# A change to a kernel

A Trainium2 kernel in Tile. Each change is traced through the code before it is run; then its result is given, and at the end why.

## The inputs

From the reference program:

~~~python
D_MODEL = 1024
BATCH = 1
SEQ = 512
DEPTH = 2
PLE_DIM = 256
D_FF = 2816
N_MIXERS = 2
CONV_KERNEL = 31
HEAD_DIM = 64
N_HEADS = D_MODEL // HEAD_DIM
N_KV_GROUPS = 4
HEADS_PER_GROUP = N_HEADS // N_KV_GROUPS
Q_DIM = N_HEADS * HEAD_DIM
KV_DIM = N_KV_GROUPS * HEAD_DIM
NSA_IN = Q_DIM + 6 * KV_DIM + 3 * N_HEADS
CMP_LEN = 32
CMP_STRIDE = 16
CMP_HIDDEN = 256
SEL_BLOCK = 64
N_SELECT = 16
WINDOW = 512
N_BUCKETS = 32
MAX_EXACT = 16
MAX_DISTANCE = 2048
Q_BLOCK = 128
SEL_Q_CHUNK = 32
RMS_EPS = 1e-6
LN_EPS = 1e-5
FORCE_SCORE = 1e9
kernel_name = "hybrid_conformer_conv_nsa_macaron_trunk"
~~~

The reference program's inputs, by name, type and shape:

~~~text
x: float32 [1, 512, 1024]
p: float32 [2, 1, 512, 256]
rel_bias: float32 [32, 16]
ffn1_norm: float32 [2, 1024]
ffn1_w_gate: float32 [2, 1024, 2816]
ffn1_w_up: float32 [2, 1024, 2816]
ffn1_w_down: float32 [2, 2816, 1024]
mix_norm: float32 [2, 1024]
ffn2_norm: float32 [2, 1024]
ffn2_w_gate: float32 [2, 1024, 2816]
ffn2_w_up: float32 [2, 1024, 2816]
ffn2_w_down: float32 [2, 2816, 1024]
ple_norm: float32 [2, 1024]
ple_w_gate: float32 [2, 1024, 1024]
ple_w_in: float32 [2, 256, 1024]
conv_w_pw1: float32 [1, 1024, 2048]
conv_b_pw1: float32 [1, 2048]
conv_w_dw: float32 [1, 31, 1024]
conv_b_dw: float32 [1, 1024]
conv_ln_g: float32 [1, 1024]
conv_ln_b: float32 [1, 1024]
conv_w_pw2: float32 [1, 1024, 1024]
conv_b_pw2: float32 [1, 1024]
nsa_w_in: float32 [1, 1024, 2608]
nsa_cmp_pos_k: float32 [1, 32, 64]
nsa_cmp_pos_v: float32 [1, 32, 64]
nsa_cmp_wk1: float32 [1, 2048, 256]
nsa_cmp_wk2: float32 [1, 256, 64]
nsa_cmp_wv1: float32 [1, 2048, 256]
nsa_cmp_wv2: float32 [1, 256, 64]
nsa_w_out: float32 [1, 1024, 1024]
final_norm: float32 [1024]
~~~

## The kernel

This version passes the check below. Parts that the changes do not touch are left out, as marked.

~~~python
import math
from contextlib import ExitStack
import numpy as np
import concourse.bass as bass
import concourse.tile as tile
from concourse import mybir
from concourse._compat import with_exitstack
F32 = mybir.dt.float32
F32R = mybir.dt.float32r
I32 = mybir.dt.int32
AF = mybir.ActivationFunctionType
OP = mybir.AluOpType
PSUM = bass.MemoryType.PSUM
DRAM = bass.MemoryType.DRAM
S, D, DFF, PLE, L = 512, 1024, 2816, 256, 2
KD, FT = D // 128, DFF // 128
TAPS = 31
CONV_ON = ("dve", "dve", "pool", "dve", "dve", "pool", "pe", "pe")
PARTS = (range(0, 12), range(12, 22))
HU = 1024
NSLOT = 24
EB = 10
SC_TO = 0.7
G, HPG, HD, KV, QD = 4, 4, 64, 256, 1024
NC = 31
def plan():
    units, kinds = [[]], ["s"]
    place = {}
    def put(key, rows, cols, kind="s"):
        w = sum(b - a for a, b in cols)
        used = sum(x[2] for x in units[-1])
        if used + w > HU or kinds[-1] != kind:
            units.append([])
            kinds.append(kind)
            used = 0
        place[key] = (len(units) - 1, used, w)
        units[-1].append((key, used, w, rows, cols))
    def ffn(n, i):
        for fs in PARTS:
            for f in fs:
                for nm in ("gate", "up"):
                    for k in range(KD):
                        put((f"ffn{n}_w_{nm}", i, k, f), k, ((f * 128, f * 128 + 128),))
            for m in range(KD):
                for f in fs:
                    put((f"ffn{n}_w_down", i, f, m), f, ((m * 128, m * 128 + 128),))
    def full(name, i, kk, ms):
        for m in ms:
            for k in range(kk):
                put((name, i, k, m), k, ((m * 128, m * 128 + 128),))
    def conv(i):
        for c in range(KD):
            for o in (c, c + KD):
                for k in range(KD):
                    put(("conv_w_pw1", i, k, o), k, ((o * 128, o * 128 + 128),))
        for c in range(KD):
            if CONV_ON[c] == "pe":
                for j in range(TAPS):
                    put(("dw", i, j, c), (c, j), ((0, 128),), "d")
        for z in range(L):
            for m in range(KD):
                for k in range(PLE // 128):
                    put(("ple_w_in", z, k, m), k, ((m * 128, m * 128 + 128),))
        for ms in (range(0, 4), range(4, 8)):
            for k in range(KD):
                for m in ms:
                    put(("conv_w_pw2", i, k, m), k, ((m * 128, m * 128 + 128),))
    def nsa():
        def proj(tag, *cols):
            for k in range(KD):
                put(("nsa_w_in", 0, k, tag), k, cols)
        kv = lambda j, g: (QD + j * KV + g * HD, QD + j * KV + g * HD + HD)
        for j in (0, 1):
            for gp in (0, 1):
                proj(("c", j, gp), (QD + j * KV + gp * 128, QD + j * KV + gp * 128 + 128))
        def group(g):
            proj(("k", g), kv(2, g), kv(4, g))
            for pr in range(2):
                o = (g * 2 + pr) * 128
                proj(("q", g, pr), (o, o + 128))
            proj(("v", g), kv(3, g), kv(5, g))
        group(0)
        proj("gates", (QD + 6 * KV, QD + 6 * KV + 48))
        for c in ("k", "v"):
            for kk in range(16):
                for mh in range(2):
                    put((f"nsa_cmp_w{c}1", 0, kk, mh), kk, ((mh * 128, mh * 128 + 128),), "r")
            for mh in range(2):
                put((f"nsa_cmp_w{c}2", 0, mh), mh, ((0, 64), (0, 64)), "r")
        for g in range(1, G):
            group(g)
        for m in range(KD):
            for k in range(4):
                put(("nsa_w_out", 0, k, m), k, ((m * 128, m * 128 + 128),))
        for ms in (range(0, 4), range(4, 8)):
            for k, m in [(k, m) for k in range(4, 8) for m in ms] if ms[0] == 0 else [(k, m) for m in ms for k in range(4, 8)]:
                put(("nsa_w_out", 0, k, m), k, ((m * 128, m * 128 + 128),))
    for i in range(L):
        ffn(1, i)
        if i == 0:
            conv(0)
        else:
            nsa()
        ffn(2, i)
        full("ple_w_gate", i, KD, range(KD))
    return units, kinds, place
UNITS, KINDS, PLACE = plan()
SMALL = {}
# ... lines 109 to 113 left out
NSMALL = _n
class Kern:
    def __init__(self, ctx, tc, aps):
        self.ctx, self.tc, self.nc = ctx, tc, tc.nc
        self.a = aps
        pool = lambda name, **kw: ctx.enter_context(tc.tile_pool(name=name, **kw))
# ... lines 120 to 124 left out
        self.dpool = pool("dram", bufs=1, space=DRAM)
# ... lines 126 to 129 left out
    def slot(self, dt=F32, w=512):
        self.uid += 1
        t = self.spool.tile([128, 512], dt, name=f"s{self.uid}", tag="s", bufs=NSLOT)
        return t
    def tmp(self, dt=F32):
        return self.ptile("t", self.tb, dt=dt)
    def ptile(self, tag, n, w=512, dt=F32):
        self.uid += 1
        return self.phase.tile([128, w], dt, name=f"{tag}{self.uid}", tag=tag, bufs=n)
    def bank(self):
        self.uid += 1
        return self.ppool.tile([128, 512], F32, name=f"b{self.uid}", tag="b", bufs=8)
    def _load(self, j):
        if KINDS[j] == "r":
            return
        t = self.wpool.tile([128, HU], F32, name=f"raw{j}", tag="raw", bufs=self.RAWB)
# ... lines 146 to 158 left out
    def _split(self, j):
        w = sum(x[2] for x in UNITS[j])
        if KINDS[j] == "r":
            t = self.wpool.tile([128, HU], F32, name=f"wr{j}", tag="wh", bufs=self.HLB)
# ... lines 163 to 166 left out
        h = self.wpool.tile([128, HU], F32R, name=f"wh{j}", tag="wh", bufs=self.HLB)
        l = self.wpool.tile([128, HU], F32R, name=f"wl{j}", tag="wl", bufs=self.HLB)
# ... lines 169 to 171 left out
    def ahead(self, j):
# ... lines 173 to 178 left out
        while self.next_raw < min(self.next_split + self.RAWB, len(UNITS)):
            self._load(self.next_raw)
            self.next_raw += 1
    def block(self, key):
        j, o, w = PLACE[key]
        self.ahead(j + self.HLB - 1)
        h, l = self.hl[j]
        return h[:, o:o + w], l[:, o:o + w]
    def mm3(self, out, st, mv, start, stop):
        mm = self.nc.tensor.matmul
        (sh, sl), (mh, ml) = st, mv
        mm(out, sh, mh, start=start, stop=False)
        mm(out, sh, ml, start=False, stop=False)
        mm(out, sl, mh, start=False, stop=stop)
    def col(self, name, i):
        o, _ = SMALL[name]
        return self.small[:, o + i:o + i + 1]
    def load_consts(self):
        nc = self.nc
        self.xs = []
        for k in range(KD):
            t = self.slot()
            nc.sync.dma_start(t, self.a["xT"][k * 128:k * 128 + 128, :])
            self.xs.append(t)
        self.small = self.cpool.tile([128, NSMALL], F32, name="small")
        nc.scalar.dma_start(self.small, self.a["small"])
        self.ident = self.cpool.tile([128, 128], F32, name="ident")
        nc.scalar.dma_start(self.ident, self.a["ident"])
        self.ones = self.cpool.tile([128, 128], F32, name="ones")
        nc.vector.memset(self.ones, 1.0)
        self.dw = self.cpool.tile([128, KD, TAPS], F32, name="dw")
        nc.scalar.dma_start(self.dw, self.a["dw"])
    def prep_start(self, name, i):
        self.gname, self.gi = name, i
        self.nXH, self.nXL = [None] * KD, [None] * KD
        self.acc = None
        self.R = None
    def prep(self, k):
        nc = self.nc
        x = self.xs[k]
        if self.gname != "final_norm":
            g = self.col(self.gname, self.gi * KD + k)
            h, l = (self.ptile("px", 16, dt=F32R) if self.gname == "ple_norm" else self.slot(F32R) for _ in range(2))
            nc.scalar.activation(h, x, AF.Copy, scale=g)
            nc.vector.scalar_tensor_tensor(l, x, g, h.bitcast(F32), op0=OP.mult, op1=OP.subtract)
            self.nXH[k], self.nXL[k] = h, l
        if k == 0:
            self.acc = self.cpool.tile([128, 512], F32, name=f"acc{self.uid}", tag="acc", bufs=1)
            nc.scalar.activation(self.acc, x, AF.Square)
        else:
            sq = self.tmp()
            nc.scalar.activation(sq, x, AF.Square)
            nc.vector.tensor_tensor(self.acc, self.acc, sq, op=OP.add)
        if k == KD - 1:
            self.X = list(zip(self.nXH, self.nXL))
    def rsqrt(self, v, n, tag):
        nc = self.nc
        y = self.tiny.tile([128, n], F32, name="y" + tag, tag="y" + tag)
        i = self.tiny.tile([128, n], I32, name="i" + tag, tag="i" + tag)
        t = self.tiny.tile([128, n], F32, name="t" + tag, tag="t" + tag)
        nc.vector.tensor_scalar(i, v.bitcast(I32), 1, None, op0=OP.logical_shift_right)
        nc.vector.tensor_scalar(y.bitcast(I32), i, -1, 0x5f3759df, op0=OP.mult, op1=OP.add)
        for _ in range(3):
            nc.vector.tensor_tensor(t, y, y, op=OP.mult)
            nc.vector.scalar_tensor_tensor(t, t, -0.5, v, op0=OP.mult, op1=OP.mult)
            nc.vector.scalar_tensor_tensor(y, t, 1.5, y, op0=OP.add, op1=OP.mult)
        return y
    def token_sums(self, acc, scale, eps):
        nc = self.nc
        p = self.bank()
        for k, t in enumerate(acc):
            nc.tensor.matmul(p, self.ones, t, start=k == 0, stop=k == len(acc) - 1)
        v = self.tiny.tile([128, 4], F32, name="v", tag="v")
        junk = self.cpool.tile([128, 128], F32, name="junk", tag="junk", bufs=2)
        for q in range(4):
            nc.vector.tensor_tensor_reduce(out=junk, in0=p[:, q * 128:q * 128 + 128], in1=self.ident, scale=1.0,
                                           scalar=0.0, op0=OP.mult, op1=OP.add, accum_out=v[:, q:q + 1])
        nc.vector.tensor_scalar(v, v, scale, eps, op0=OP.mult, op1=OP.add)
        return v
    def spread(self, r):
        nc = self.nc
        p = self.bank()
        for q in range(4):
            nc.tensor.transpose(p[:, q * 128:q * 128 + 128], r[:, q:q + 1].to_broadcast([128, 128]), self.ident)
        R = self.cpool.tile([128, 512], F32, name="R", tag="R", bufs=1)
        nc.scalar.activation(R, p, AF.Copy)
        return R
    def rfin(self, acc):
        v = self.token_sums([acc], 1.0 / D, 1e-6)
        r = self.rsqrt(v, 4, "r")
        yield
        self.R = self.spread(r)
        yield
    def ffn(self, n, i, nxt):
        nc = self.nc
        X = self.X
        g, u, d = (f"ffn{n}_w_{s}" for s in ("gate", "up", "down"))
        fin = self.rfin(self.acc)
        for pi, fs in enumerate(PARTS):
            hid = {}
            def finish(f, pg, pu):
                R = self.R
                gr, ur = self.tmp(), self.tmp()
                nc.vector.tensor_tensor(gr, pg, R, op=OP.mult)
                nc.scalar.activation(gr, gr, AF.Silu)
                nc.vector.tensor_tensor(ur, pu, R, op=OP.mult)
                nc.vector.tensor_tensor(ur, ur, gr, op=OP.mult)
                h, l = self.ptile("hid", 24, dt=F32R), self.ptile("hid", 24, dt=F32R)
                nc.scalar.activation(h, ur, AF.Copy)
                nc.vector.tensor_tensor(l, ur, h.bitcast(F32), op=OP.subtract)
                hid[f] = (h, l)
            for f in fs:
# ... lines 291 to 305 left out
                finish(f, pg, pu)
            last = pi == len(PARTS) - 1
            if last:
                self.prep_start(*nxt)
            for m in range(KD):
                p = self.bank()
                for f in fs:
                    self.mm3(p, self.block((d, i, f, m)), hid[f], f == fs[0], f == fs[-1])
                nc.vector.scalar_tensor_tensor(self.xs[m], p, 0.5, self.xs[m], op0=OP.mult, op1=OP.add)
                if last:
                    self.prep(m)
    def z_tiles(self):
        nc = self.nc
        self.zd = [self.dpool.tile([D, S], F32, name=f"z{i}") for i in range(L)]
        for i in range(L):
            P = []
            for k in range(PLE // 128):
                t, h, l = self.ptile("pt", 2), self.ptile("ph", 4, dt=F32R), self.ptile("ph", 4, dt=F32R)
                nc.gpsimd.dma_start(t, self.a["pT"][i, k * 128:k * 128 + 128, :])
                nc.scalar.activation(h, t, AF.Copy)
                nc.vector.tensor_tensor(l, t, h.bitcast(F32), op=OP.subtract)
                P.append((h, l))
            for m in range(KD):
                p = self.bank()
                for k in range(PLE // 128):
                    self.mm3(p, self.block(("ple_w_in", i, k, m)), P[k], k == 0, k == PLE // 128 - 1)
                t = self.tmp()
                nc.scalar.activation(t, p, AF.Copy)
                nc.gpsimd.dma_start(self.zd[i][m * 128:m * 128 + 128, :], t)
                yield
    def ple(self, i, nxt):
        nc = self.nc
        X = self.X
        pacc = self.acc
        self.prep_start(*nxt)
        Z = []
        for m in range(KD):
            Z.append(self.ptile("z", 3))
            nc.gpsimd.dma_start(Z[m], self.zd[i][m * 128:m * 128 + 128, :])
        fin = self.rfin(pacc)
        def finish(m, p):
            t = self.tmp()
            nc.vector.tensor_tensor(t, p, self.R, op=OP.mult)
            nc.scalar.activation(t, t, AF.Sigmoid)
            nc.vector.tensor_tensor(t, t, Z[m], op=OP.mult)
            nc.vector.tensor_tensor(self.xs[m], self.xs[m], t, op=OP.add)
            self.prep(m)
        wait = []
        for m in range(KD):
            p = self.bank()
            for k in range(KD):
                self.mm3(p, self.block(("ple_w_gate", i, k, m)), X[k], k == 0, k == KD - 1)
            wait.append((m, p))
            if m in (0, 2):
                next(fin)
            if m >= 2:
                for w in wait:
                    finish(*w)
                wait = []
# ... lines 365 to 391 left out
    def dw_pe(self, c, U, Y, upool):
        nc = self.nc
        h = upool.tile([128, S + TAPS - 1], F32R, name=f"uh{c}", tag="uh", bufs=2)
        l = upool.tile([128, S + TAPS - 1], F32R, name=f"ul{c}", tag="ul", bufs=2)
# ... lines 396 to 404 left out
    def conv(self, nxt):
        nc = self.nc
        X, U, Y = self.X, {}, {}
        if True:
            upool = self.phase
            queues = {"dve": [], "pool": [], "pe": []}
            def pump(which, n):
                q = queues[which]
                while n > 0 and q:
                    try:
                        next(q[0])
                        n -= 1
                    except StopIteration:
                        q.pop(0)
            fin = self.rfin(self.acc)
            def glu(c, pa, pg):
                R = self.R
# ... lines 422 to 430 left out
            for c in range(KD):
                U[c] = upool.tile([128, S + TAPS - 1], F32, name=f"u{c}", tag="u", bufs=KD)
# ... lines 433 to 442 left out
                for p, o in ((pa, c), (pg, c + KD)):
                    for k in range(KD):
                        self.mm3(p, self.block(("conv_w_pw1", 0, k, o)), X[k], k == 0, k == KD - 1)
                    if c == 1 and p is pa:
                        next(fin)
                        glu(*wait)
                    pump("dve", 5)
                    pump("pool", 4)
                glu(c, pa, pg)
            while any(queues.values()):
                pump("pe", 2)
                pump("dve", 2)
                pump("pool", 1)
        fill = self.z_tiles()
        pm = self.bank()
        for c in range(KD):
            nc.tensor.matmul(pm, self.ones, Y[c], start=c == 0, stop=c == KD - 1)
        ps = None
        for c in range(KD):
            nc.vector.scalar_tensor_tensor(Y[c], pm, -1.0 / D, Y[c], op0=OP.mult, op1=OP.add)
            next(fill)
        SQ = []
        for c in range(KD):
            t = self.ptile("sq", KD)
            nc.scalar.activation(t, Y[c], AF.Square)
            SQ.append(t)
        v = self.token_sums(SQ, 1.0 / D, 1e-5)
        for _ in range(4):
            next(fill)
        R = self.spread(self.rsqrt(v, 4, "r"))
        for _ in fill:
            pass
        V = []
        for c in range(KD):
            h, l = self.ptile("sq", KD, dt=F32R), self.ptile("u", KD, S + TAPS - 1, F32R)[:, :512]
            nc.vector.tensor_tensor(Y[c], Y[c], R, op=OP.mult)
            nc.scalar.activation(Y[c], Y[c], AF.Silu, scale=self.col("conv_ln_g", c), bias=self.col("conv_ln_b", c))
            nc.scalar.activation(h, Y[c], AF.Copy)
            nc.vector.tensor_tensor(l, Y[c], h.bitcast(F32), op=OP.subtract)
            V.append((h, l))
        self.prep_start(*nxt)
        for ms in (range(0, 4), range(4, 8)):
            P = {m: self.bank() for m in ms}
# ... lines 486 to 491 left out
    def bias_tables(self):
        nc = self.nc
        tab = self.cpool.tile([32, 16], F32, name="tab")
# ... lines 495 to 505 left out
        self.skew = self.dpool.tile([16, 128 * 641], F32, name="skew")
        nc.gpsimd.dma_start(self.skew.rearrange("h (p n) -> h p n", n=641)[:, :, :640],
                            ext[:16, None, :].to_broadcast([16, 128, 640]))
    def tt_load(self, g, heads):
        for a in heads:
            t = self.ptile("tt", 7)
            h = g * HPG + a
            self.nc.sync.dma_start(t, self.skew[h, 127:127 + 128 * 640].rearrange("(p n) -> p n", n=640)[:, :512])
            self.TT[g, a] = t
    def proj(self, tag, rows=128):
        p = self.bank()
        for k in range(KD):
            self.mm3(p[:rows], self.block(("nsa_w_in", 0, k, tag)), self.X[k], k == 0, k == KD - 1)
            yield
        self.pout = p
    def proj_k(self, g):
        nc, R = self.nc, self.R
        yield from self.proj(("k", g))
        p, KT = self.pout, self.KT[g % 2]
        t = self.tmp()
        nc.vector.tensor_tensor(t, p, R, op=OP.mult)
        for br, sl, ot in ((0, slice(0, 64), slice(64, 128)), (1, slice(64, 128), slice(0, 64))):
            nc.scalar.activation(KT[sl, 0, br, 32:], t[sl], AF.Copy)
            nc.vector.tensor_tensor(KT[sl, 1, br, 32:], t[sl], KT[sl, 0, br, 32:].bitcast(F32), op=OP.subtract)
            nc.sync.dma_start(KT[ot, :, br, 32:].bitcast(F32), KT[sl, :, br, 32:].bitcast(F32))
    def kc_into(self, g):
        nc, KT = self.nc, self.KT[g % 2]
        nc.scalar.activation(KT[:, 0, 1, :32], self.kc[:, g, :], AF.Copy)
        nc.vector.tensor_tensor(KT[:, 1, 1, :32], self.kc[:, g, :], KT[:, 0, 1, :32].bitcast(F32), op=OP.subtract)
    def proj_q(self, g, pr):
        nc, R = self.nc, self.R
        yield from self.proj(("q", g, pr))
        t, h, l = self.tmp(), self.tmp(F32R), self.tmp(F32R)
        nc.vector.scalar_tensor_tensor(t, self.pout, -HD ** -0.5, R, op0=OP.mult, op1=OP.mult)
        nc.scalar.activation(h, t, AF.Copy)
        nc.vector.tensor_tensor(l, t, h.bitcast(F32), op=OP.subtract)
        Q = self.phase.tile([128, 2, 512], F32R, name=f"q{g}{pr}", tag="q", bufs=4)
        lo, hi = slice(0, 64), slice(64, 128)
        for a, dst, src, sl in ((0, lo, h, lo), (1, hi, h, hi), (0, hi, l, lo), (1, lo, l, hi)):
            nc.sync.dma_start(Q[dst, a, :].bitcast(F32), src[sl].bitcast(F32))
        self.Q[g, pr] = Q
    def proj_v(self, g):
        nc, R = self.nc, self.R
        yield from self.proj(("v", g))
        t = self.tmp()
        nc.vector.tensor_tensor(t, self.pout, R, op=OP.mult)
        self.vt = t
    def put_v(self):
        nc, t = self.nc, self.vt
        p = self.bank()
        for kt in range(4):
            nc.tensor.transpose(p[:, kt * 128:kt * 128 + 128], t[:, kt * 128:kt * 128 + 128], self.ident)
        V = self.V
        p8 = p.rearrange("p (i d) -> p i d", d=64)
        hv, lv = (V[:, i, :1024].rearrange("p (i d) -> p i d", d=128)[:, :, 64:] for i in range(2))
        nc.scalar.activation(hv, p8, AF.Copy)
        nc.vector.tensor_tensor(lv, p8, hv.bitcast(F32), op=OP.subtract)
    def proj_group(self, g):
        yield from self.proj_k(g)
        self.kc_into(g)
        for pr in range(2):
            yield from self.proj_q(g, pr)
        yield from self.proj_v(g)
    def proj_gates(self):
        nc = self.nc
        yield from self.proj("gates", 48)
        t = self.tmp()
        nc.vector.tensor_tensor(t[:48], self.pout[:48], self.R[:48], op=OP.mult)
        p = self.bank()
        for q in range(4):
            nc.tensor.transpose(p[:, q * 48:q * 48 + 48], t[:48, q * 128:q * 128 + 128], self.ident[:48, :48])
        nc.scalar.activation(self.gates, p[:, :192].rearrange("p (q c) -> p q c", q=4), AF.Sigmoid)
    def cmp_in(self, j, first):
        nc = self.nc
        KC, wait = {}, []
        if first:
            fin = self.rfin(self.acc)
        for gp in range(2):
            p = self.bank()
            for k in range(KD):
                self.mm3(p, self.block(("nsa_w_in", 0, k, ("c", j, gp))), self.X[k], k == 0, k == KD - 1)
            wait.append((gp, p))
            if first:
                next(fin)
        for gp, p in wait:
            for s in range(2):
                t = self.ptile("e", EB, 516)
                o = 1 - s
                sl, ot = slice(s * 64, s * 64 + 64), slice(o * 64, o * 64 + 64)
                nc.vector.tensor_tensor(t[sl, o:o + 512], p[sl], self.R[sl], op=OP.mult)
                nc.sync.dma_start(t[ot, s:s + 512], t[sl, o:o + 512])
                KC[gp * 2 + s] = t
        B = []
        for q4 in range(4):
            b = self.slot()
            bv = b[:, :496].rearrange("p (a n) -> p a n", a=4)
            for g in range(G):
                src = KC[g][:, 1:1 + 512].rearrange("p (c q e) -> p q c e", q=8, e=2)
                pp0 = q4 * 4
                in0 = src[:, pp0 % 8:pp0 % 8 + 4, pp0 // 8:pp0 // 8 + NC, 0]
                nc.gpsimd.tensor_tensor(bv[:, :, g * NC:g * NC + NC], in0,
                                        self.pos[:, j, pp0:pp0 + 4, None].to_broadcast([128, 4, NC]), op=OP.add)
            B.append(bv)
        return B
    def compress(self, j, B):
        nc = self.nc
        c = "kv"[j]
        P = [self.bank(), self.bank()]
        for kk in range(16):
            for mh in range(2):
                w, _ = self.block((f"nsa_cmp_w{c}1", 0, kk, mh))
                nc.tensor.matmul(P[mh][:, :124], w, B[kk // 4][:, kk % 4, :], start=kk == 0, stop=kk == 15)
        hid = self.tmp()[:, :256].rearrange("p (m g c) -> p m g c", m=2, g=G)
        nc.gpsimd.memset(hid, 0.0)
        for mh in range(2):
            nc.scalar.activation(hid[:, mh, :, :NC], P[mh][:, :124].rearrange("p (g c) -> p g c", g=G),
                                 AF.Gelu_apprx_tanh)
        W2 = [self.block((f"nsa_cmp_w{c}2", 0, mh))[0] for mh in range(2)]
        if j == 0:
            p = self.bank()
            for mh in range(2):
                nc.tensor.matmul(p[:, :128], W2[mh], hid[:, mh].rearrange("p g c -> p (g c)"), start=mh == 0, stop=mh == 1)
            nc.scalar.activation(self.kc, p[:, :128].rearrange("p (g c) -> p g c", g=G), AF.Copy)
            return
        rep = self.tmp()
        p = self.bank()
        for g in range(G):
            for mh in range(2):
                r = rep[:, mh * 128:mh * 128 + 128]
                nc.vector.tensor_copy(r.rearrange("p (a c) -> p a c", a=4),
                                      hid[:, mh, g, None, :].to_broadcast([128, 4, 32]))
                nc.tensor.matmul(p[:, g * 128:g * 128 + 128], r, W2[mh], start=mh == 0, stop=mh == 1)
        t = self.tmp()
        nc.vector.tensor_tensor(t.rearrange("p (g n) -> p g n", g=G), p.rearrange("p (g n) -> p g n", g=G),
                                self.cmask[:, None, :].to_broadcast([128, G, 128]), op=OP.mult)
        nc.scalar.activation(self.vc[:, 0], t, AF.Copy)
        nc.vector.tensor_tensor(self.vc[:, 1], t, self.vc[:, 0].bitcast(F32), op=OP.subtract)
    def scores(self, job):
        nc = self.nc
        g, qt, brs = job
        KT = self.KT[g % 2]
        nk, ncb = (qt + 1) * 128, min(NC, 7 + 8 * qt)
        win = "w" in brs
        names = ([("c", 0)] if win else []) + [(b, 1 + "sw".index(b)) for b in brs]
        nb = len(names)
        J = self.J[job] = {}
        self.uid += 1
        sm = self.tiny.tile([128, HPG, 3], F32, name=f"sm{self.uid}", tag="sm", bufs=3)
        mn = self.tiny.tile([128, HPG, 3], F32, name=f"mn{self.uid}", tag="mn", bufs=3)
        if win:
            J["ec"] = ec = self.ec[:, qt]
        cb = self.bank() if win and qt == 3 else None
        for a in range(HPG):
            Q = self.Q[g, a // 2][:, a % 2, qt * 128:qt * 128 + 128]
            src, e = {}, self.ptile("e", EB, 516)
            if len(brs) == 2:
                p = self.bank()
                for i in range(2):
                    nc.tensor.matmul(p[:, :320].rearrange("p (b n) -> p b n", b=2), Q, KT[:, i, :, :160],
                                     start=i == 0, stop=i == 1)
                src = {"s": p[:, 32:160], "w": p[:, 192:320], "c": p[:, 160:160 + ncb]}
                J[a, "s"], J[a, "w"] = e[:, :128], e[:, 128:256]
            else:
# ... lines 669 to 683 left out
            TT = self.TT[g, a]
            for b, bi in names:
                if b == "c":
                    x0 = 415 - 128 * qt
                    dst, bias = ec[:, a, :ncb], TT[:, x0:x0 + 16 * (ncb - 1) + 1:16]
                else:
                    dst, bias = J[a, b], TT[:, 384 - 128 * qt:512]
                nc.vector.tensor_tensor_reduce(out=dst, in0=src[b], in1=bias, scale=1.0, scalar=3e38, op0=OP.add,
                                               op1=OP.min, accum_out=mn[:, a, bi:bi + 1])
                nc.scalar.activation(dst, dst, AF.Exp, scale=-1.0, bias=mn[:, a, bi:bi + 1],
                                     accum_out=sm[:, a, bi:bi + 1])
            sel = slice(0, 3) if nb == 3 else slice(0, 3, 2) if win else slice(1, 2)
            f, gt = sm[:, a, sel], self.gates[:, qt, (g * HPG + a) * 3:(g * HPG + a) * 3 + 3][:, sel]
            nc.vector.tensor_scalar(f, f, 1e-30, None, op0=OP.max)
            nc.vector.reciprocal(f, f)
            nc.vector.tensor_tensor(f, f, gt, op=OP.mult)
            if qt == 0:
                nc.vector.tensor_tensor(sm[:, a, 0:1], sm[:, a, 0:1], self.rowmask, op=OP.mult)
            for b, bi in names:
                dst = ec[:, a, :ncb] if b == "c" else J[a, b]
                nc.gpsimd.tensor_scalar(dst, dst, sm[:, a, bi:bi + 1], 1.0, op0=OP.mult, op1=OP.mult)
            yield
    def values(self, job):
        nc = self.nc
        g, qt, brs = job
        J = self.J.pop(job)
        units = [(b, kt) for b in brs for kt in range(qt + 1)] + ([("c", 0)] if "w" in brs else [])
        for n, (b, kt) in enumerate(units):
            p = self.bank()
            if b == "c":
                nc.tensor.transpose(p[:, :128], J["ec"].rearrange("p a c -> p (a c)"), self.ident)
                self.ecn += 1
                T = self.ect[self.ecn % 2]
                for i in range(2):
                    sl = slice(i * 64, i * 64 + 64)
                    nc.scalar.activation(T[sl, 0, i * 128:i * 128 + 128], p[sl, :128], AF.Copy)
                    nc.vector.tensor_tensor(T[sl, 1, i * 128:i * 128 + 128], p[sl, :128],
                                            T[sl, 0, i * 128:i * 128 + 128].bitcast(F32), op=OP.subtract)
                h, l = T[:, 0], T[:, 1]
            else:
                for a in range(HPG):
                    nc.tensor.transpose(p[:, a * 128:a * 128 + 128], J[a, b][:, kt * 128:kt * 128 + 128], self.ident)
                h, l = self.tmp(F32R), self.tmp(F32R)
                nc.scalar.activation(h, p, AF.Copy)
                nc.vector.tensor_tensor(l, p, h.bitcast(F32), op=OP.subtract)
            self.flush()
            if qt == 3 and brs == "s" and kt == 0:
                self.put_v()
            self.pend = (g, qt, b, kt, h, l, n == 0 and "s" in brs, n == len(units) - 1 and "w" in brs)
            yield
    def flush(self):
        nc = self.nc
        if not self.pend:
            return
        g, qt, b, kt, h, l, first, last = self.pend
        self.pend = None
        if first:
            self.O = self.bank()
        O, V = self.O[:, :256], self.V
        if b == "c":
            st = [self.vc[:, i, g * 128:g * 128 + 128] for i in range(2)]
            mms = [(st[0], h), (st[0], l), (st[1], h)]
        else:
            o = (kt * 2 + "sw".index(b)) * 128
            hv, lv = (t.rearrange("p (r e q) -> p e r q", r=2, e=2) for t in (h, l))
            mms = []
            for par in range(2):
                st = [V[:, i, o + 64 * (1 - par):o + 64 * (1 - par) + 128] for i in range(2)]
                mms += [(st[0], hv[:, par]), (st[0], lv[:, par]), (st[1], hv[:, par])]
        for i, (st, mv) in enumerate(mms):
            nc.tensor.matmul(O, st, mv, start=first and i == 0, stop=last and i == len(mms) - 1)
        if last:
            src = O.rearrange("p (r q) -> p r q", r=2)
            if qt == 3:
                self.OT[g] = [self.slot() for _ in range(2)]
            for pr in range(2):
                nc.scalar.activation(self.OT[g][pr][:, qt * 128:qt * 128 + 128], src[:, pr], AF.Copy)
    def osplit(self, g):
        nc = self.nc
        for pr in range(2):
            t = self.OT[g][pr]
            h, l = (self.slot(F32R) if g < 2 else self.ptile("e", EB, 516, F32R)[:, :512] for _ in range(2))
            nc.scalar.activation(h, t, AF.Copy)
            nc.vector.tensor_tensor(l, t, h.bitcast(F32), op=OP.subtract)
            self.OS[g * 2 + pr] = (h, l)
    def wout_a(self):
        nc = self.nc
        for g in range(2):
            self.osplit(g)
        self.xs = []
        for m in range(KD):
            t = self.slot()
            nc.sync.dma_start(t, self.xd[m * 128:m * 128 + 128, :])
            self.xs.append(t)
        for m in range(KD):
            p = self.bank()
            for k in range(4):
                self.mm3(p, self.block(("nsa_w_out", 0, k, m)), self.OS[k], k == 0, k == 3)
                yield
            nc.vector.tensor_tensor(self.xs[m], p, self.xs[m], op=OP.add)
    def merge(self, gens):
        order = sorted(((a + (b - a) * (i + 0.5) / n, gi) for gi, (_, n, a, b) in enumerate(gens) for i in range(n)))
        for _, gi in order:
            next(gens[gi][0], None)
    def nsa(self, nxt):
        nc = self.nc
        self.TT, self.Q, self.J, self.OT, self.OS = {}, {}, {}, {}, {}
        self.ecn, self.pend = 0, None
        P = self.phase
        self.xd = self.dpool.tile([D, S], F32, name="xd")
        for m in range(KD):
            nc.gpsimd.dma_start(self.xd[m * 128:m * 128 + 128, :], self.xs[m])
        self.pos = P.tile([128, 2, 16], F32, name="pos")
        nc.gpsimd.dma_start(self.pos, self.a["pos"])
        self.cmask = P.tile([128, 128], F32, name="cmask")
        nc.gpsimd.dma_start(self.cmask, self.a["cmask"])
        self.rowmask = P.tile([128, 1], F32, name="rowmask")
        nc.gpsimd.dma_start(self.rowmask, self.a["rowmask"])
        self.gates = P.tile([128, 4, 48], F32, name="gates")
        self.kc = P.tile([128, G, 32], F32, name="kc")
        self.ec = P.tile([128, 4, HPG, 32], F32, name="ec")
        nc.gpsimd.memset(self.ec, 0.0)
        self.vc = P.tile([128, 2, 512], F32R, name="vc")
        self.KT = [P.tile([128, 2, 2, 544], F32R, name=f"kt{i}") for i in range(2)]
        self.V = P.tile([128, 2, 1088], F32R, name="v")
        self.ect = [P.tile([128, 2, 256], F32R, name=f"ect{i}") for i in range(2)]
        for t in self.KT:
            nc.gpsimd.memset(t[:, :, 0, :32].bitcast(F32), 0.0)
        for t in (self.V,):
            nc.gpsimd.memset(t[:, :, :1024].rearrange("p e (i d) -> p e i d", d=128)[:, :, :, :64].bitcast(F32), 0.0)
            nc.gpsimd.memset(t[:, :, 1024:].bitcast(F32), 0.0)
        for t in self.ect:
            nc.gpsimd.memset(t.bitcast(F32), 0.0)
        self.X = self.X
        BK = self.cmp_in(0, True)
        self.tt_load(0, range(4))
        BV = self.cmp_in(1, False)
        for _ in self.proj_k(0):
            pass
        for pr in range(2):
            for _ in self.proj_q(0, pr):
                pass
        for _ in self.proj_v(0):
            pass
        for _ in self.proj_gates():
            pass
        self.compress(0, BK)
        self.kc_into(0)
        self.compress(1, BV)
        jobs = [(g, qt, b) for g in range(G) for qt, b in
                ((3, "s"), (3, "w"), (2, "s"), (2, "w"), (1, "s"), (1, "w"), (0, "sw"))]
        fill = {}
        for _ in self.scores(jobs[0]):
            pass
        for n, job in enumerate(jobs):
            g, qt, b = job
            gens = [(self.values(job), len(b) * (qt + 1) + ("w" in b), 0.0, 1.0)]
            if n + 1 < len(jobs):
                gens.append((self.scores(jobs[n + 1]), 4, 0.0, SC_TO))
            k = n % 7
            if k == 0:
                fill = self.proj_group(g + 1) if g < 3 else self.wout_a()
                if g < 3:
                    self.tt_load(g + 1, range(3))
            if k < 6:
                gens.append((fill, (9, 8, 6, 6, 4, 4)[k], 0.0, 1.0))
            self.merge(gens)
            if k == 5:
                for _ in fill:
                    pass
                if g < 3:
                    self.tt_load(g + 1, (3,))
        self.flush()
        for g in (2, 3):
            self.osplit(g)
        self.prep_start(*nxt)
        for ms in (range(0, 4), range(4, 8)):
            B = {m: self.bank() for m in ms}
            for k, m in [(k, m) for k in range(4, 8) for m in ms] if ms[0] == 0 else [(k, m) for m in ms for k in range(4, 8)]:
                self.mm3(B[m], self.block(("nsa_w_out", 0, k, m)), self.OS[k], k == 4, k == 7)
                if k == 7:
                    nc.vector.tensor_tensor(self.xs[m], B[m], self.xs[m], op=OP.add)
                    self.prep(m)
    def final(self):
        nc = self.nc
        for _ in self.rfin(self.acc):
            pass
        for m in range(KD):
            o = self.tmp()
            nc.vector.scalar_tensor_tensor(o, self.xs[m], self.col("final_norm", m), self.R, op0=OP.mult, op1=OP.mult)
            nc.sync.dma_start(self.a["out"][m * 128:m * 128 + 128, :], o)
    def run(self):
        def phase():
            return self.tc.tile_pool(name="phase", bufs=1, reuse_waits="tile")
        self.load_consts()
        for i in range(L):
            self.tb = 8
            with phase() as self.phase:
                if i == 0:
                    self.prep_start("ffn1_norm", 0)
                    for k in range(KD):
                        self.prep(k)
                self.ffn(1, i, ("mix_norm", i))
            self.tb = 8
            with phase() as self.phase:
                if i == 0:
                    self.conv(("ffn2_norm", i))
                    self.bias_tables()
                else:
                    self.nsa(("ffn2_norm", i))
            self.tb = 8
            with phase() as self.phase:
                self.ffn(2, i, ("ple_norm", i))
                self.ple(i, ("ffn1_norm", 1) if i == 0 else ("final_norm", 0))
                if i == L - 1:
                    self.final()
_INS = ["w", "xT", "pT", "small", "ident", "dw", "rel_bias", "onehot", "pos", "cmask", "rowmask"]
@with_exitstack
def tile_trunk(ctx, tc, *aps):
    ctx.enter_context(tc.manual_schedule())
    Kern(ctx, tc, dict(zip(_INS + ["out"], aps))).run()
# ... lines 905 to 938 left out
def kernel(**inputs):
# ... lines 940 to 945 left out
    args = [nc.dram_tensor(f"in_{n}", arrays[n].shape, mybir.dt.from_np(arrays[n].dtype), kind="ExternalInput").ap()
            for n in _INS]
    args.append(nc.dram_tensor("out_0", (D, S), F32, kind="ExternalOutput").ap())
# ... lines 949 to 953 left out
~~~

## The check

Each version is built for the chip and then run in the instruction-level simulator with its race detector on. The run must end, and the outputs must be finite and agree with the reference within bounds. A version can fail by a data race, a semaphore race, a deadlock, NaN or inf, wrong values, a read of memory that it has not written, or a refusal by the build. The simulator fills memory that was never written with NaN and refuses most reads of bytes that still belong to an earlier tile. Tile gives a tile its slot at its first write; tiles of one tag take their slots in the order in which the code first writes them, while other ready work may be reordered; a deadlock over slots is found when the kernel is built.

## Change 1, to the kernel above

~~~diff
--- before.py
+++ after.py
@@ -19,8 +19,9 @@
 PARTS = (range(0, 12), range(12, 22))
 HU = 1024
 NSLOT = 24
-EB = 10
+EB = 8
 SC_TO = 0.7
+DEPTH = 2
 G, HPG, HD, KV, QD = 4, 4, 64, 256, 1024
 NC = 31
 def plan():
@@ -57,10 +58,7 @@
             if CONV_ON[c] == "pe":
                 for j in range(TAPS):
                     put(("dw", i, j, c), (c, j), ((0, 128),), "d")
-        for z in range(L):
-            for m in range(KD):
-                for k in range(PLE // 128):
-                    put(("ple_w_in", z, k, m), k, ((m * 128, m * 128 + 128),))
+        full("ple_w_in", 0, PLE // 128, range(KD))
         for ms in (range(0, 4), range(4, 8)):
             for k in range(KD):
                 for m in ms:
@@ -79,8 +77,8 @@
                 o = (g * 2 + pr) * 128
                 proj(("q", g, pr), (o, o + 128))
             proj(("v", g), kv(3, g), kv(5, g))
+        proj("gates", (QD + 6 * KV, QD + 6 * KV + 48))
         group(0)
-        proj("gates", (QD + 6 * KV, QD + 6 * KV + 48))
         for c in ("k", "v"):
             for kk in range(16):
                 for mh in range(2):
@@ -89,9 +87,8 @@
                 put((f"nsa_cmp_w{c}2", 0, mh), mh, ((0, 64), (0, 64)), "r")
         for g in range(1, G):
             group(g)
-        for m in range(KD):
-            for k in range(4):
-                put(("nsa_w_out", 0, k, m), k, ((m * 128, m * 128 + 128),))
+        full("nsa_w_out", 0, 4, range(KD))
+        full("ple_w_in", 1, PLE // 128, range(KD))
         for ms in (range(0, 4), range(4, 8)):
             for k, m in [(k, m) for k in range(4, 8) for m in ms] if ms[0] == 0 else [(k, m) for m in ms for k in range(4, 8)]:
                 put(("nsa_w_out", 0, k, m), k, ((m * 128, m * 128 + 128),))
@@ -314,34 +311,33 @@
                 nc.vector.scalar_tensor_tensor(self.xs[m], p, 0.5, self.xs[m], op0=OP.mult, op1=OP.add)
                 if last:
                     self.prep(m)
-    def z_tiles(self):
-        nc = self.nc
-        self.zd = [self.dpool.tile([D, S], F32, name=f"z{i}") for i in range(L)]
-        for i in range(L):
-            P = []
+    def z_tiles(self, i, P):
+        nc = self.nc
+        for k in range(PLE // 128):
+            t, (h, l) = self.tmp(), P[k]
+            nc.sync.dma_start(t, self.a["pT"][i, k * 128:k * 128 + 128, :])
+            nc.scalar.activation(h, t, AF.Copy)
+            nc.vector.tensor_tensor(l, t, h.bitcast(F32), op=OP.subtract)
+        for m in range(KD):
+            p = self.bank()
             for k in range(PLE // 128):
-                t, h, l = self.ptile("pt", 2), self.ptile("ph", 4, dt=F32R), self.ptile("ph", 4, dt=F32R)
-                nc.gpsimd.dma_start(t, self.a["pT"][i, k * 128:k * 128 + 128, :])
-                nc.scalar.activation(h, t, AF.Copy)
-                nc.vector.tensor_tensor(l, t, h.bitcast(F32), op=OP.subtract)
-                P.append((h, l))
-            for m in range(KD):
-                p = self.bank()
-                for k in range(PLE // 128):
-                    self.mm3(p, self.block(("ple_w_in", i, k, m)), P[k], k == 0, k == PLE // 128 - 1)
-                t = self.tmp()
-                nc.scalar.activation(t, p, AF.Copy)
-                nc.gpsimd.dma_start(self.zd[i][m * 128:m * 128 + 128, :], t)
-                yield
+                self.mm3(p, self.block(("ple_w_in", i, k, m)), P[k], k == 0, k == PLE // 128 - 1)
+            t = self.tmp()
+            nc.scalar.activation(t, p, AF.Copy)
+            nc.sync.dma_start(self.zd[i][m * 128:m * 128 + 128, :], t)
+            yield
     def ple(self, i, nxt):
         nc = self.nc
         X = self.X
         pacc = self.acc
         self.prep_start(*nxt)
         Z = []
-        for m in range(KD):
-            Z.append(self.ptile("z", 3))
-            nc.gpsimd.dma_start(Z[m], self.zd[i][m * 128:m * 128 + 128, :])
+        def load(m):
+            if m < KD:
+                Z.append(self.ptile("z", 3))
+                nc.sync.dma_start(Z[m], self.zd[i][m * 128:m * 128 + 128, :])
+        for m in range(3):
+            load(m)
         fin = self.rfin(pacc)
         def finish(m, p):
             t = self.tmp()
@@ -349,6 +345,7 @@
             nc.scalar.activation(t, t, AF.Sigmoid)
             nc.vector.tensor_tensor(t, t, Z[m], op=OP.mult)
             nc.vector.tensor_tensor(self.xs[m], self.xs[m], t, op=OP.add)
+            load(m + 3)
             self.prep(m)
         wait = []
         for m in range(KD):
@@ -453,21 +450,23 @@
                 pump("pe", 2)
                 pump("dve", 2)
                 pump("pool", 1)
-        fill = self.z_tiles()
+        P = [(self.ptile("ph", 4, dt=F32R), self.ptile("ph", 4, dt=F32R)) for _ in range(PLE // 128)]
+        fill = self.z_tiles(0, P)
         pm = self.bank()
         for c in range(KD):
             nc.tensor.matmul(pm, self.ones, Y[c], start=c == 0, stop=c == KD - 1)
         ps = None
         for c in range(KD):
             nc.vector.scalar_tensor_tensor(Y[c], pm, -1.0 / D, Y[c], op0=OP.mult, op1=OP.add)
-            next(fill)
+            if c % 2:
+                next(fill)
         SQ = []
         for c in range(KD):
             t = self.ptile("sq", KD)
             nc.scalar.activation(t, Y[c], AF.Square)
             SQ.append(t)
         v = self.token_sums(SQ, 1.0 / D, 1e-5)
-        for _ in range(4):
+        for _ in range(2):
             next(fill)
         R = self.spread(self.rsqrt(v, 4, "r"))
         for _ in fill:
@@ -615,31 +614,35 @@
             for mh in range(2):
                 w, _ = self.block((f"nsa_cmp_w{c}1", 0, kk, mh))
                 nc.tensor.matmul(P[mh][:, :124], w, B[kk // 4][:, kk % 4, :], start=kk == 0, stop=kk == 15)
+            yield
         hid = self.tmp()[:, :256].rearrange("p (m g c) -> p m g c", m=2, g=G)
         nc.gpsimd.memset(hid, 0.0)
         for mh in range(2):
             nc.scalar.activation(hid[:, mh, :, :NC], P[mh][:, :124].rearrange("p (g c) -> p g c", g=G),
                                  AF.Gelu_apprx_tanh)
+        yield
         W2 = [self.block((f"nsa_cmp_w{c}2", 0, mh))[0] for mh in range(2)]
+        p = self.bank()
         if j == 0:
-            p = self.bank()
             for mh in range(2):
                 nc.tensor.matmul(p[:, :128], W2[mh], hid[:, mh].rearrange("p g c -> p (g c)"), start=mh == 0, stop=mh == 1)
             nc.scalar.activation(self.kc, p[:, :128].rearrange("p (g c) -> p g c", g=G), AF.Copy)
             return
-        rep = self.tmp()
-        p = self.bank()
+        rep = [self.tmp() for _ in range(2)]
+        for mh in range(2):
+            nc.vector.tensor_copy(rep[mh].rearrange("p (g a c) -> p g a c", g=G, a=4),
+                                  hid[:, mh, :, None, :].to_broadcast([128, G, 4, 32]))
+        yield
         for g in range(G):
             for mh in range(2):
-                r = rep[:, mh * 128:mh * 128 + 128]
-                nc.vector.tensor_copy(r.rearrange("p (a c) -> p a c", a=4),
-                                      hid[:, mh, g, None, :].to_broadcast([128, 4, 32]))
-                nc.tensor.matmul(p[:, g * 128:g * 128 + 128], r, W2[mh], start=mh == 0, stop=mh == 1)
+                nc.tensor.matmul(p[:, g * 128:g * 128 + 128], rep[mh][:, g * 128:g * 128 + 128], W2[mh],
+                                 start=mh == 0, stop=mh == 1)
         t = self.tmp()
         nc.vector.tensor_tensor(t.rearrange("p (g n) -> p g n", g=G), p.rearrange("p (g n) -> p g n", g=G),
                                 self.cmask[:, None, :].to_broadcast([128, G, 128]), op=OP.mult)
         nc.scalar.activation(self.vc[:, 0], t, AF.Copy)
         nc.vector.tensor_tensor(self.vc[:, 1], t, self.vc[:, 0].bitcast(F32), op=OP.subtract)
+        yield
     def scores(self, job):
         nc = self.nc
         g, qt, brs = job
@@ -655,6 +658,17 @@
         if win:
             J["ec"] = ec = self.ec[:, qt]
         cb = self.bank() if win and qt == 3 else None
+        def weigh(a):
+            sel = slice(0, 3) if nb == 3 else slice(0, 3, 2) if win else slice(1, 2)
+            f, gt = sm[:, a, sel], self.gates[:, qt, (g * HPG + a) * 3:(g * HPG + a) * 3 + 3][:, sel]
+            nc.vector.tensor_scalar(f, f, 1e-30, None, op0=OP.max)
+            nc.vector.reciprocal(f, f)
+            nc.vector.tensor_tensor(f, f, gt, op=OP.mult)
+            if qt == 0:
+                nc.vector.tensor_tensor(sm[:, a, 0:1], sm[:, a, 0:1], self.rowmask, op=OP.mult)
+            for b, bi in names:
+                dst = ec[:, a, :ncb] if b == "c" else J[a, b]
+                nc.gpsimd.tensor_scalar(dst, dst, sm[:, a, bi:bi + 1], 1.0, op0=OP.mult, op1=OP.mult)
         for a in range(HPG):
             Q = self.Q[g, a // 2][:, a % 2, qt * 128:qt * 128 + 128]
             src, e = {}, self.ptile("e", EB, 516)
@@ -692,17 +706,11 @@
                                                op1=OP.min, accum_out=mn[:, a, bi:bi + 1])
                 nc.scalar.activation(dst, dst, AF.Exp, scale=-1.0, bias=mn[:, a, bi:bi + 1],
                                      accum_out=sm[:, a, bi:bi + 1])
-            sel = slice(0, 3) if nb == 3 else slice(0, 3, 2) if win else slice(1, 2)
-            f, gt = sm[:, a, sel], self.gates[:, qt, (g * HPG + a) * 3:(g * HPG + a) * 3 + 3][:, sel]
-            nc.vector.tensor_scalar(f, f, 1e-30, None, op0=OP.max)
-            nc.vector.reciprocal(f, f)
-            nc.vector.tensor_tensor(f, f, gt, op=OP.mult)
-            if qt == 0:
-                nc.vector.tensor_tensor(sm[:, a, 0:1], sm[:, a, 0:1], self.rowmask, op=OP.mult)
-            for b, bi in names:
-                dst = ec[:, a, :ncb] if b == "c" else J[a, b]
-                nc.gpsimd.tensor_scalar(dst, dst, sm[:, a, bi:bi + 1], 1.0, op0=OP.mult, op1=OP.mult)
+            if a:
+                weigh(a - 1)
             yield
+        weigh(HPG - 1)
+        yield
     def values(self, job):
         nc = self.nc
         g, qt, brs = job
@@ -726,17 +734,13 @@
                 h, l = self.tmp(F32R), self.tmp(F32R)
                 nc.scalar.activation(h, p, AF.Copy)
                 nc.vector.tensor_tensor(l, p, h.bitcast(F32), op=OP.subtract)
-            self.flush()
-            if qt == 3 and brs == "s" and kt == 0:
-                self.put_v()
-            self.pend = (g, qt, b, kt, h, l, n == 0 and "s" in brs, n == len(units) - 1 and "w" in brs)
+            self.pend.append((g, qt, b, kt, h, l, n == 0 and "s" in brs, n == len(units) - 1 and "w" in brs))
+            if len(self.pend) > DEPTH:
+                self.flush()
             yield
     def flush(self):
         nc = self.nc
-        if not self.pend:
-            return
-        g, qt, b, kt, h, l, first, last = self.pend
-        self.pend = None
+        g, qt, b, kt, h, l, first, last = self.pend.pop(0)
         if first:
             self.O = self.bank()
         O, V = self.O[:, :256], self.V
@@ -758,6 +762,8 @@
                 self.OT[g] = [self.slot() for _ in range(2)]
             for pr in range(2):
                 nc.scalar.activation(self.OT[g][pr][:, qt * 128:qt * 128 + 128], src[:, pr], AF.Copy)
+            if qt == 0 and g < G - 1:
+                self.put_v()
     def osplit(self, g):
         nc = self.nc
         for pr in range(2):
@@ -781,6 +787,7 @@
                 self.mm3(p, self.block(("nsa_w_out", 0, k, m)), self.OS[k], k == 0, k == 3)
                 yield
             nc.vector.tensor_tensor(self.xs[m], p, self.xs[m], op=OP.add)
+        yield from self.z_tiles(1, [(self.slot(F32R), self.slot(F32R)) for _ in range(PLE // 128)])
     def merge(self, gens):
         order = sorted(((a + (b - a) * (i + 0.5) / n, gi) for gi, (_, n, a, b) in enumerate(gens) for i in range(n)))
         for _, gi in order:
@@ -788,7 +795,7 @@
     def nsa(self, nxt):
         nc = self.nc
         self.TT, self.Q, self.J, self.OT, self.OS = {}, {}, {}, {}, {}
-        self.ecn, self.pend = 0, None
+        self.ecn, self.pend = 0, []
         P = self.phase
         self.xd = self.dpool.tile([D, S], F32, name="xd")
         for m in range(KD):
@@ -814,48 +821,45 @@
             nc.gpsimd.memset(t[:, :, 1024:].bitcast(F32), 0.0)
         for t in self.ect:
             nc.gpsimd.memset(t.bitcast(F32), 0.0)
-        self.X = self.X
+        def drain(gen):
+            for _ in gen:
+                pass
         BK = self.cmp_in(0, True)
         self.tt_load(0, range(4))
         BV = self.cmp_in(1, False)
-        for _ in self.proj_k(0):
-            pass
+        drain(self.proj_gates())
+        drain(self.proj_k(0))
         for pr in range(2):
-            for _ in self.proj_q(0, pr):
-                pass
-        for _ in self.proj_v(0):
-            pass
-        for _ in self.proj_gates():
-            pass
-        self.compress(0, BK)
-        self.kc_into(0)
-        self.compress(1, BV)
+            drain(self.proj_q(0, pr))
         jobs = [(g, qt, b) for g in range(G) for qt, b in
                 ((3, "s"), (3, "w"), (2, "s"), (2, "w"), (1, "s"), (1, "w"), (0, "sw"))]
-        fill = {}
-        for _ in self.scores(jobs[0]):
-            pass
+        self.merge([(self.proj_v(0), 9, 0, 0.45), (self.scores(jobs[0]), 5, 0, 1), (self.compress(0, BK), 18, 0.45, 1)])
+        self.kc_into(0)
+        self.put_v()
         for n, job in enumerate(jobs):
             g, qt, b = job
+            k = n % 7
             gens = [(self.values(job), len(b) * (qt + 1) + ("w" in b), 0.0, 1.0)]
             if n + 1 < len(jobs):
-                gens.append((self.scores(jobs[n + 1]), 4, 0.0, SC_TO))
-            k = n % 7
-            if k == 0:
-                fill = self.proj_group(g + 1) if g < 3 else self.wout_a()
-                if g < 3:
-                    self.tt_load(g + 1, range(3))
-            if k < 6:
-                gens.append((fill, (9, 8, 6, 6, 4, 4)[k], 0.0, 1.0))
+                gens.append((self.scores(jobs[n + 1]), 5, 0.0, SC_TO))
+            if n == 0:
+                gens.append((self.compress(1, BV), 20, 0.0, 1.0))
+            if n == 1 or (k == 0 and 0 < g < G - 1):
+                fill, shares = self.proj_group(g + 1), (9, 8, 6, 6, 4, 4) if g else (0, 12, 8, 7, 5, 5)
+                self.tt_load(g + 1, range(3))
+            if k == 0 and g == G - 1:
+                fill, shares = self.wout_a(), (9, 8, 8, 7, 6, 6, 6)
+            if n and k < len(shares):
+                gens.append((fill, shares[k], 0.0, 1.0))
             self.merge(gens)
-            if k == 5:
-                for _ in fill:
-                    pass
-                if g < 3:
-                    self.tt_load(g + 1, (3,))
-        self.flush()
+            if k == 5 and g < G - 1:
+                drain(fill)
+                self.tt_load(g + 1, (3,))
+        while self.pend:
+            self.flush()
         for g in (2, 3):
             self.osplit(g)
+        drain(fill)
         self.prep_start(*nxt)
         for ms in (range(0, 4), range(4, 8)):
             B = {m: self.bank() for m in ms}
@@ -875,6 +879,7 @@
     def run(self):
         def phase():
             return self.tc.tile_pool(name="phase", bufs=1, reuse_waits="tile")
+        self.zd = [self.dpool.tile([D, S], F32, name=f"z{i}") for i in range(L)]
         self.load_consts()
         for i in range(L):
             self.tb = 8
@@ -884,7 +889,7 @@
                     for k in range(KD):
                         self.prep(k)
                 self.ffn(1, i, ("mix_norm", i))
-            self.tb = 8
+            self.tb = 8 if i == 0 else 10
             with phase() as self.phase:
                 if i == 0:
                     self.conv(("ffn2_norm", i))
~~~

### Trace

1. The diff, hunk by hunk.
   - Constants: `EB` 10→8 (tag "e"); new `DEPTH = 2`.
   - `plan`: `ple_w_in` layer 0 stays in conv, layer 1 moves behind `nsa_w_out` k 0–3; gates move before `group(0)`.
   - `z_tiles(i, P)`: one layer per call, "t" tiles in place of "pt", DMAs on sync.
   - `ple`: Z loads spread out over tag "z" (3).
   - `conv`: fewer `next(fill)`.
   - `compress`: a generator with two `rep` tiles.
   - `scores`: `weigh` runs one head late, with a fifth yield.
   - `values`/`flush`: `pend` is a list; `put_v` moves to the last flush of a group.
   - `wout_a`: ends with `z_tiles(1, …)` on four "s" slots.
   - `nsa`: new merges and shares.
   - `run`: `zd` is created early; tb is 10 in layer 1's mixer.

2. Weight order. `block` calls `self.ahead(j + self.HLB - 1)`, so units should be consumed in plan order, or nearly. (`_load`, `_split` and `ahead` are partly left out.) Plan: c blocks, gates, k0, q00, q01, v0, cmp k, cmp v, groups 1–3, `nsa_w_out` k<4, `ple_w_in` 1, `nsa_w_out` k≥4. Use: `cmp_in` twice, `drain(self.proj_gates())`, `proj_k(0)`, `proj_q`, then a merge. In it `proj_v(0)` takes 9 steps, the last at 0.45·8.5/9 = 0.425, and `compress(0)` starts at 0.45+0.55·0.5/18 = 0.465, so v0 is fully used first. `compress(1)` is the only block user at n=0; `proj_group(1)` begins at n=1. `wout_a` loops m then k<4, as `full` does, then takes `("ple_w_in", 1, k, m)`, matching the keys. `drain(fill)` precedes the k≥4 blocks. Order agrees, and in conv `for _ in fill` ends before `conv_w_pw2`.

3. Step counts. `compress(0)`: 16 yields, one more, then return: 18 calls, 18 given. So `self.kc` is written before `self.kc_into(0)`. `compress(1)`: 16+1+1+1 = 19 yields, and `vc` is written before the last; 20 given. `scores`: four yields plus the one after `weigh(HPG - 1)`: 5 given. `values` for (3,"w"): 4+1 = 5 = `len(b) * (qt + 1) + 1`. `proj_group`: 32 yields; shares 12+8+7+5+5 = 37 for g=0, and a drain at k=5. `wout_a`: 32+8 = 40 yields; shares sum to 50, and `next(..., None)` tolerates the surplus. `shares` is unset at n=0, but `if n and` stops before it.

4. Does `scores(jobs[0])`, now before `kc_into(0)`, read unwritten KT columns? Job 0 is (0,3,"s") and `win` is false, so its names hold only "s"; the compressed score is only named when "w" is present. The score matmuls for that form are left out, so which columns they read is not printed. Gates, Q, TT and KT[0], but for the columns that `kc_into(0)` writes, are written before the merge. Job 1, the first "c", is scored at n=0, after `kc_into(0)`.

5. `put_v` and V. Group 0: `put_v()` follows the first merge, after `self.vt` is set, and precedes any flush. For group g, `proj_v(g+1)` is drained at k=5. The last unit (g,0,"c") is appended at k=6 and stays pending; it is flushed when the second unit after it plus one make three in `pend`. FIFO pops leave no group-g read of V behind it, and the next pop, (g+1,3,"s",0), comes after `put_v`. `vt` is not replaced meanwhile, since `proj_v(g+2)` comes 24 blocks into the next fill. V holds the right group at each read.

6. Delayed reads of `ect`. Two tiles alternate per "c" unit. The closest "c" units are (1,"w") and (0,"sw"), three units apart, so the same tile returns after at least six units; a flush lags by two. No pending entry is overwritten.

7. Tag "t" with 10 buffers. Pending entries hold 2×2 tiles between steps, 6 just before a flush. At n=0: hid plus two rep = 3, total 9; the last `t` is written after the rep matmuls, at a point where pend holds 4. Later: vt 1 + 6 = 7; `proj_q` adds 3 to 4 pending. z_tiles adds one at a time. Every count is at most 10, with each release earlier in code.

8. Tag "e" with 8. `cmp_in` takes 4+4, each read by the Pool adds at once. Then one job's 4 under `values` and 4 of the next `scores`: 8. `values(n)` emits all its transposes inside merge n, and `pend` keeps only the PSUM copies in "t", so job n's four are released before merge n+1 writes. `osplit` of g=2,3 takes exactly 8 after the last job. It fits exactly.

9. Tag "s", 24. Early: X 16 + BK 4 + BV 4 = 24. OT[0] is first written in job 2, after `compress(1)` finished in job 0. In `wout_a`: X is dead (`proj_group(3)` drained at n=19); OS 8 + xs 8 + OT[2], OT[3] 4 + P 4 = 24, OT[0] and OT[1] having been released by `osplit`. P is first written at n=25. `prep` then wants 16: OS 8, P 4 and OT 4 are all read before it. Also exact.

10. PSUM, 8 banks. n=0: O, two compress P, cb, score p, values p: 6. Later: O, cb, score p, values p, fill p: 5; `put_v` adds one. Groups open at the same time are in different banks; `rep` matmuls keep start at each g's first, after the previous g has finished. The Trainium skill says a `first_mm` clears bits for the whole bank × quadrants, not data, so finished groups keep their sums.

11. `rep` values. `rep[mh]` viewed (g a c) from `hid[:, mh, :, None, :]` gives at g·128 the same block that the old `r` held. The pattern has three free dims plus partitions, on VectorE in SBUF: within the 4-D operand layout. hid is zeroed past NC.

12. `ple`: `finish(m)` reads Z[m], then `load(m + 3)`; finishes run 0..7, so Z indices match and three slots suffice. `zd` exists before conv; z0 is written in conv, z1 in nsa, each ahead of its `ple`. The Trainium skill says DMAs on one queue are not ordered in completion, but these are Tile-tracked DRAM tiles, so a wait is generated.

13. `weigh` late: `sm[:, a]` columns are per head, `J` and `ec` are the job's own, and the final call precedes the last yield, so `values` sees weighted tiles. TT: 4+3 = 7 of 7; the eighth load follows the last scoring of the old group. Space: "e" gives up 2×2064 bytes, "t" gains 2×2048, so it does not grow.

14. Weighing: every moved read has its writer earlier, and the tight pools fit exactly. The riskiest new access is the "s" slots of P in `wout_a`, closed by `osplit` having consumed OT[0] and OT[1]; next is V, closed by `put_v` under `if last`. A pass is the forecast.

Verdict before the run: it passes the check (chance of passing: 88 in 100).

### Result

The version passed the check.

## Why change 1 passed

A near version deadlocked:

~~~text
DeadlockException: Deadlock detected!
Tile z581_6639 (needed by I-6640, InstDMACopy from kernel.py::337) is waiting for a slot of tag 'z' of pool 'phase' (bufs=3); all of that tag's slots are held by z578_6633, z579_6635, z580_6637.
If the tiles on a line above must be live at the same time, raise bufs= for their tag or give some of them another tag.
  line 950, in kernel: with _tile.TileContext(nc) as tc:
~~~

From that version to this one:

~~~diff
--- before.py
+++ after.py
@@ -333,7 +333,10 @@
         self.prep_start(*nxt)
         Z = []
-        for m in range(KD):
-            Z.append(self.ptile("z", 3))
-            nc.sync.dma_start(Z[m], self.zd[i][m * 128:m * 128 + 128, :])
+        def load(m):
+            if m < KD:
+                Z.append(self.ptile("z", 3))
+                nc.sync.dma_start(Z[m], self.zd[i][m * 128:m * 128 + 128, :])
+        for m in range(3):
+            load(m)
         fin = self.rfin(pacc)
         def finish(m, p):
@@ -343,4 +346,5 @@
             nc.vector.tensor_tensor(t, t, Z[m], op=OP.mult)
             nc.vector.tensor_tensor(self.xs[m], self.xs[m], t, op=OP.add)
+            load(m + 3)
             self.prep(m)
         wait = []
~~~

The place nearest to breaking is `ple`: eight Z loads share tag "z" with three slots. Here three loads come first, and `load(m + 3)` stands in `finish(m)` after `nc.vector.tensor_tensor(t, t, Z[m], op=OP.mult)`. The fourth tile therefore asks for a slot only after the code's last read of Z[0].

The near version issued all eight loads on `nc.sync` before any `finish`. Its message names the fourth tile, z581, waiting on z578, z579 and z580; their releases need reads of Z that come later in the code. The message does not name what kept those reads from running. Likely the blocked copy held up other sync-queue work, such as the weight loads that the gate matmuls need; `_load` is left out, so the queue is not printed.

The kernel before the change had the same eager loop and passed. Its loads were on `nc.gpsimd`, and the printed lines of `ple` put no other work there; likely that protected it.

The deciding rule comes from the check's statement of slots (a slot is given at first write, in code order per tag) and the message: a tile that must wait for a slot must not block the work that frees it.

On a chip. No chip run of this version is shown, and a pass in the simulator leaves that open.

The trace in hindsight. The forecast was right. Step 12 decided it: `finish(m)` reads Z[m], "then `load(m + 3)`", and finishes run 0 to 7, so three slots suffice. It did not say what an eager loop on sync would do. One claim is too strong: step 13 calls `ec` the job's own, but `ec = self.ec[:, qt]` is a slice that the job of the same qt in the next group writes again; that is harmless, since it is scored again only after `values` has emitted the transpose that reads it. Recounted and right: 18 and 19 for `compress`, 40 `wout_a` yields against 50 shares, 24 "s" slots with P first written at n=25, 8 "e" tiles, 7 TT tiles. Step 6's "at least six" units is in fact at least eight. Step 2 rests on the partly left-out `ahead`, and step 4 leaves open which columns the hidden score matmuls read; the pass settles both for the simulator only.

To carry over. Under `tc.manual_schedule()`, when DMA loads into a tag with fewer slots than tiles move to another queue, check that each load beyond the slot count is issued after the code's last read of the tile whose slot it takes, or that nothing those reads need can be queued behind it.
